# A change to a kernel

A Trainium2 kernel in raw Bass for eight cores. Each change is traced through the code before it is run; then its result is given, and at the end why.

## The inputs

From the reference program:

~~~python
D_MODEL = 1024
BATCH = 8
SEQ = 4096
DEPTH = 1
ATTN_HEAD_DIM = 64
ATTN_PATTERNS = ((128, 1), (512, 4), (2048, 16))
HEADS_PER_PATTERN = 8
N_ATTN_HEADS = HEADS_PER_PATTERN * len(ATTN_PATTERNS)
ATTN_QKV = N_ATTN_HEADS * ATTN_HEAD_DIM
ATTN_OUT = HEADS_PER_PATTERN * ATTN_HEAD_DIM
ATTN_BLOCK = 128
ALIBI_MAX_EXP = 8.0
SSD_EXPAND = 2
SSD_INNER = SSD_EXPAND * D_MODEL
SSD_HEAD_DIM = 64
SSD_HEADS = SSD_INNER // SSD_HEAD_DIM
SSD_STATE = 128
SSD_GROUPS = 4
SSD_CONV = 4
SSD_CHUNK = 128
SSD_CONV_DIM = SSD_INNER + 2 * SSD_GROUPS * SSD_STATE
D_FF = 2816
EPS = 1e-6
IN_COLS = 3 * ATTN_QKV + SSD_INNER + SSD_CONV_DIM + SSD_HEADS + 2 * D_MODEL
kernel_name = "hybrid_dilated_attn_ssd_macaron"
def setup_inputs(seed: int = 0) -> dict:
    key = jax.random.key(seed)
    ks = jax.random.split(key, 24)
    f32 = jnp.float32
    def normal(k, shape, scale):
        return jax.random.normal(k, shape, f32) * scale
    def gain(k, n):
        return 1.0 + 0.02 * jax.random.normal(k, (DEPTH, n), f32)
    dt = jnp.exp(jax.random.uniform(ks[12], (DEPTH, SSD_HEADS), f32,
                                    minval=math.log(1e-3), maxval=math.log(1e-1)))
    return {
        "x": normal(ks[0], (BATCH, SEQ, D_MODEL), 1.0),
        "ffn1_norm": gain(ks[1], D_MODEL),
        "ffn1_w_gate": normal(ks[2], (DEPTH, D_MODEL, D_FF), D_MODEL ** -0.5),
        "ffn1_w_up": normal(ks[3], (DEPTH, D_MODEL, D_FF), D_MODEL ** -0.5),
        "ffn1_w_down": normal(ks[4], (DEPTH, D_FF, D_MODEL), D_FF ** -0.5),
        "mix_norm": gain(ks[5], D_MODEL),
        "w_in": normal(ks[6], (DEPTH, D_MODEL, IN_COLS), D_MODEL ** -0.5),
        "q_norm": gain(ks[7], ATTN_HEAD_DIM),
        "k_norm": gain(ks[8], ATTN_HEAD_DIM),
        "conv_w": normal(ks[9], (DEPTH, SSD_CONV, SSD_CONV_DIM), SSD_CONV ** -0.5),
        "conv_b": normal(ks[10], (DEPTH, SSD_CONV_DIM), 0.02),
        "dt_bias": dt + jnp.log(-jnp.expm1(-dt)),
        "a_log": jnp.log(jax.random.uniform(ks[13], (DEPTH, SSD_HEADS), f32, minval=1.0, maxval=16.0)),
        "d_skip": 1.0 + 0.1 * jax.random.normal(ks[14], (DEPTH, SSD_HEADS), f32),
        "ssd_norm": gain(ks[15], SSD_INNER),
        "w_attn_branch": normal(ks[16], (DEPTH, ATTN_OUT, D_MODEL), ATTN_OUT ** -0.5),
        "w_ssd_branch": normal(ks[17], (DEPTH, SSD_INNER, D_MODEL), SSD_INNER ** -0.5),
        "w_out": normal(ks[18], (DEPTH, D_MODEL, D_MODEL), D_MODEL ** -0.5),
        "ffn2_norm": gain(ks[19], D_MODEL),
        "ffn2_w_gate": normal(ks[20], (DEPTH, D_MODEL, D_FF), D_MODEL ** -0.5),
        "ffn2_w_up": normal(ks[21], (DEPTH, D_MODEL, D_FF), D_MODEL ** -0.5),
        "ffn2_w_down": normal(ks[22], (DEPTH, D_FF, D_MODEL), D_FF ** -0.5),
    }
~~~

## The kernel

This version passes the check below. Parts that the changes do not touch are left out, as marked.

~~~python
import math
from collections import deque
from contextlib import ExitStack
import numpy as np
import concourse.bass as bass
import concourse.mybir as mybir
from concourse.bass_utils import run_bass_kernel_spmd
F32 = mybir.dt.float32
BF16 = mybir.dt.bfloat16
I32 = mybir.dt.int32
AF = mybir.ActivationFunctionType
ALU = mybir.AluOpType
S = 4096
# ... lines 14 to 22 left out
SBUF_LIMIT = 229344
# ... lines 24 to 27 left out
        self.reads = set()
# ... lines 29 to 41 left out
class Unit:
    __slots__ = ("eng", "calls", "preds", "succs", "dur", "lat", "table", "mode", "prio", "idx", "key", "size", "wait", "ready", "ev", "end", "at", "note")
    def __init__(self, eng, prio, idx):
# ... lines 45 to 55 left out
        self.at = 0.0
# ... lines 57 to 96 left out
    def activation(self, out, in_, func, scale=None, bias=None):
        self.call = ("activation", (), {"out": out, "in_": in_, "func": func, "scale": scale, "bias": bias})
        n = elems(out)
        self.dur += 0.2 + n * 0.00084 + (0.09 if bias is not None else 0.0)
        for name, sets in TABLES.items():
            if func == AF_BY_NAME[name]:
                self.table = sets
# ... lines 104 to 113 left out
    def tensor_copy(self, out, in_):
        self.call = ("tensor_copy", (out, in_,), {})
        self.dur += 0.16 + elems(out) * 0.00102
# ... lines 117 to 125 left out
class KB:
# ... lines 127 to 148 left out
    def tile(self, name, shape, dtype, high=False):
        n = 1
        for x in shape[1:]:
            n *= x
        size = (n * (2 if dtype == BF16 else 4) + 31) // 32 * 32
        spans = sorted(b.span for b in self.live)
        if high:
            at = SBUF_LIMIT
            for lo, hi in reversed(spans):
                if at - hi >= size:
                    break
                at = min(at, lo)
            off = at - size
        else:
            off = self.base
            for lo, hi in spans:
                if lo - off >= size:
                    break
                off = max(off, hi)
        assert off >= self.base and off + size <= SBUF_LIMIT, (name, off, size, [(b.name, b.span) for b in self.live])
        self.serial += 1
        t = self.nc.alloc_sbuf_tensor_at(f"{name}_{self.serial}", list(shape), dtype, offset=off)
        b = Buf(name, t)
        b.span = (off, off + size)
        for (lo, hi), trk in self.gone:
            if lo < off + size and off < hi:
                b.trk.reads |= trk.units()
        self.live.append(b)
        return b
    def free(self, *bufs):
        for b in bufs:
            if isinstance(b, (list, tuple)):
                self.free(*b)
            else:
                self.live.remove(b)
                b.dead = True
                self.gone.append((b.span, b.trk))
# ... lines 186 to 191 left out
    def _unit(self, eng):
        u = Unit(eng, self.prio, len(self.units))
        self.units.append(u)
# ... lines 195 to 218 left out
    def op(self, eng, fn, reads=(), writes=(), sig=True):
        if eng != "pe":
            pr = [b for b in reads if b.is_psum]
            if pr:
                writes = list(writes) + [b for b in pr if b not in writes]
            u = self._unit(eng)
        else:
            if self.open is None:
                self.open = self._unit("pe")
            u = self.open
        pr = Probe()
        fn(pr)
        u.dur += pr.dur
        if pr.table is not None:
            u.table = pr.table
        if pr.mode is not None:
            if u.mode is None:
                u.mode = [pr.mode, pr.mode]
            elif u.mode[1] != pr.mode:
                u.dur += 0.1
                u.mode[1] = pr.mode
        u.calls.append(pr.call)
        self._link(u, reads, writes)
        if eng == "pe" and sig and not self.grouped:
            self.open = None
    def dma(self, q, out_buf, out_ap, in_buf, in_ap, key=None, at=0.0):
# ... lines 245 to 247 left out
        u.at = at
# ... lines 249 to 251 left out
        u.calls.append(("dma_start", (), {"out": out_ap, "in_": in_ap}))
# ... lines 253 to 258 left out
    def schedule(self):
        units = self.units
        for u in units:
            u.wait = len(u.preds)
            u.ready = u.at
            for p in u.preds:
                p.succs.append(u)
        free = {e: 0.0 for e in self.engs}
# ... lines 267 to 270 left out
        for u in units:
            if u.wait == 0:
                ready[u.eng].append(u)
# ... lines 274 to 278 left out
        def pick(e):
# ... lines 280 to 282 left out
            now = free[e]
# ... lines 284 to 299 left out
        while len(order) < len(units):
# ... lines 301 to 310 left out
            elif u.at > 0.0:
# ... lines 312 to 317 left out
            free[e] = end
# ... lines 319 to 323 left out
            order.append(u)
            stale.add(e)
            for v in u.succs:
# ... lines 327 to 329 left out
                if v.wait == 0:
                    ready[v.eng].append(v)
# ... lines 332 to 374 left out
def mm(k, out_buf, out_ap, l_buf, l_ap, r_buf, r_ap, start, stop, sig=None):
    reads = (l_buf if isinstance(l_buf, list) else [l_buf]) + (r_buf if isinstance(r_buf, list) else [r_buf])
    k.op("pe", lambda e: e.matmul(out_ap, l_ap, r_ap, start=start, stop=stop), reads=reads, writes=[out_buf],
         sig=stop if sig is None else sig)
# ... lines 379 to 429 left out
class Norm:
    def __init__(self, k, C, nm, ssq):
        self.k, self.C, self.ssq = k, C, ssq
        self.sq = [k.tile(f"{nm}_sq{i}", [128, 512], BF16) for i in range(2)]
        self.lnv = k.tile(nm + "_lnv", [128, 512], F32)
        self.rstd = self.lnv
    def tiles(self):
        return self.sq + [self.lnv]
# ... lines 438 to 440 left out
    def total(self, c):
        sq = self.sq[c % 2]
        mm(self.k, self.ssq, self.ssq[:, :], self.C["ones"], self.C["ones"][:, :], sq, sq[:, :], c == 0, c == 7, sig=True)
    def root(self):
        k, C, ssq, lnv, rstd = self.k, self.C, self.ssq, self.lnv, self.rstd
        k.op("act", lambda e: e.activation(out=lnv[:, :], in_=ssq[:, :], func=AF.Ln, scale=1.0 / 1024, bias=C["eps"][:, 0:1]),
             reads=[ssq, C["eps"]], writes=[lnv])
        k.op("act", lambda e: e.activation(out=rstd[:, :], in_=lnv[:, :], func=AF.Exp, scale=-0.5), reads=[lnv], writes=[rstd])
    def apply(self, X, c, gcol, out_buf, out_ap):
        k, vec, rstd = self.k, self.C["vec"], self.rstd
# ... lines 451 to 453 left out
def gu_items(k, nm, wg, wu, scr, nG, cast_first):
# ... lines 455 to 468 left out
    for G in range(nG):
        for jb in range(11):
            for which in range(2):
                items.append(make(G, jb, which))
    return items
def down_items(k, nm, wd, scr, nG, cast_first):
# ... lines 475 to 486 left out
    for G in range(nG):
        for m in range(8):
            items.append(make(G, m))
    return items
def gate_up(k, H, act, gu, rot, th, s1, side):
    for jb in range(11):
        gt, ut = gu.get(), gu.get()
        for jj in range(2):
# ... lines 495 to 497 left out
            for c in range(8):
                mm(k, pg, pg[:, :], gt, gt[:, c, ms], H, H[:, c, :], c == 0, c == 7)
# ... lines 500 to 505 left out
            for c in range(8):
                mm(k, pu, pu[:, :], ut, ut[:, c, ms], H, H[:, c, :], c == 0, c == 7)
# ... lines 508 to 516 left out
def down(k, X, act, dn, rot, side, after=None):
    for m in range(8):
        dt = dn.get()
        pb = rot()
        for kc in range(22):
            mm(k, pb, pb[:, :], dt, dt[:, kc, :], act, act[:, kc, :], kc == 0, kc == 21)
# ... lines 523 to 532 left out
def ffn1_thread(k, C, W, R):
    xT, xp, x1p, hp_, hbs = W["xT"], W["xp"], W["x1p"], W["hTp"], W["hb"]
# ... lines 535 to 544 left out
    def stat_tasks(X):
        q = []
        for c in range(9):
# ... lines 548 to 552 left out
            q.append(f)
        q.append(nrm.root)
# ... lines 555 to 564 left out
    for G in range(8):
        X = Xs[G % 2]
        Xn = Xs[(G + 1) % 2]
        hb = hbs[G % len(hbs)]
# ... lines 569 to 590 left out
        for c in range(8):
            nrm.apply(X, c, V_NM, hb, hb[:, c, :])
            yield (0.0, 0.5)
        k.dma("pool", hp_[G], hv[:, :, tc], hb, hb[:, :, :])
        W["hready"] = G
def ssd_items(k, W, scr, dg_scr, order):
# ... lines 597 to 623 left out
    for what, tb, g, t in order:
        items.append(weight(tb, g, t) if what == "w" else diag(g, t))
# ... lines 626 to 637 left out
def ssd_tables(k, C, dg_scr, dsk, tmp):
    vec = C["vec"]
    ident = C["ident"]
    for g in range(4):
        for t in range(2):
            tm = tmp[t]
            for q in range((16, 8)[t]):
                col = V_CW + cjof(g, q // 4 + 4 * t) * 4 + q % 4
                k.op("dve", lambda e: e.tensor_scalar(out=tm[:, q * 128:(q + 1) * 128], in0=ident[:, :], scalar1=vec[:, col:col + 1],
                                                      scalar2=None, op0=ALU.mult), reads=[ident, vec], writes=[tm])
            n = (16, 8)[t]
            k.dma("pool", dg_scr[g][t], dg_scr[g][t].t.ap()[:, 0:n * 128], tm, tm[:, 0:n * 128], key="dg_scr")
        for hp in range(4):
            col = V_DSK + 4 * g + hp
            k.op("dve", lambda e: e.tensor_scalar(out=dsk[:, 4 * g + hp, :], in0=ident[:, :], scalar1=vec[:, col:col + 1],
                                                  scalar2=None, op0=ALU.mult), reads=[ident, vec], writes=[dsk])
def ssd_thread(k, C, W, R):
    vec, tri, ident, ones = C["vec"], C["tri"], C["ident"], C["ones"]
    A, PB, PT, PY, PS = R["A"], R["PB"], R["PT"], R["PY"], R["PS"]
    ws = R["ws"]
    rawb, xsT, BT, CT, sz = R["rawb"], R["xsT"], R["BT"], R["CT"], R["sz"]
    xdt, xdd, Btok, CBm, ar, Ea, Eb, Cp = R["xdt"], R["xdd"], R["Btok"], R["CBm"], R["ar"], R["Ea"], R["Eb"], R["Cp"]
    S32, Sbf, yv, yb, dsk, tail = R["S32"], R["Sbf"], R["yv"], R["yb"], R["dsk"], R["tail"]
    lnv, rsy = R["lnv"], R["rsy"]
    dt_, acs, dsb, cdb = R["dt"], R["acs"], R["dsb"], R["cdb"]
    xb, ab, at, wdt = R["xb"], R["ab"], R["at"], R["wdt"]
    acsE = R["acsE"]
    dtb_row, nega = R["dtb_row"], R["nega"]
    acs_d, eac_d, ynp = W["acs_d"], W["eac_d"], W["ynp"]
    ynv = W["ynT"].t.ap().rearrange("(j p) t -> p j t", p=128)
    its = [(tb, g) for tb in range(8) for g in range(4)]
    cnt = {"a": 0, "e": 0, "s": 0}
    def abank():
        cnt["a"] += 1
        return A[cnt["a"] % len(A)]
    def prep(tb):
        hb = W["hb"][tb % len(W["hb"])]
# ... lines 675 to 681 stand in the diff
        k.op("dve", lambda e: e.tensor_tensor(out=xb[:, :, :], in0=pd[:, 0:128].rearrange("p (c h) -> p c h", c=4),
                                              in1=b3(dtb_row[:, :], [128, 4, 32], 1), op=ALU.add),
             reads=[pd, dtb_row], writes=[xb])
        yield (2.0, 1.0)
        k.op("dve", lambda e: e.scalar_tensor_tensor(out=ab[:, :, :], in0=xb[:, :, :], scalar=-1.0, in1=xb[:, :, :],
                                                     op0=ALU.mult, op1=ALU.max), reads=[xb], writes=[ab])
        k.op("act", lambda e: e.activation(out=ab[:, :, :], in_=ab[:, :, :], func=AF.Exp, scale=-1.0), reads=[ab], writes=[ab])
        k.op("act", lambda e: e.activation(out=ab[:, :, :], in_=ab[:, :, :], func=AF.Ln, bias=1.0), reads=[ab], writes=[ab])
        yield (0.0, 3.0)
        k.op("dve", lambda e: e.scalar_tensor_tensor(out=d_[:, :, :], in0=xb[:, :, :], scalar=0.0, in1=ab[:, :, :],
                                                     op0=ALU.max, op1=ALU.add), reads=[xb, ab], writes=[d_])
# ... lines 693 to 702 stand in the diff
        k.op("dve", lambda e: e.tensor_copy(fl(a_), pc[:, 0:128]), reads=[pc], writes=[a_])
        k.op("act", lambda e: e.activation(out=fl(c_), in_=pc[:, 128:256], func=AF.Exp), reads=[pc], writes=[c_])
        k.op("dve", lambda e: e.tensor_tensor(out=fl(s_), in0=pc[:, 128:256], in1=fl(a_), op=ALU.subtract),
             reads=[pc, a_], writes=[s_])
        k.op("act", lambda e: e.activation(out=acsE[:, :], in_=lnv[0:32, :], func=AF.Exp), reads=[lnv], writes=[acsE])
        k.op("act", lambda e: e.activation(out=s_[:, :, :], in_=s_[:, :, :], func=AF.Exp), reads=[s_], writes=[s_])
        for buf, sb in ((acs_d, lnv), (eac_d, acsE)):
            o = bass.AP(buf[b].t, 0, [[128, 32], [32 * 128, 4], [1, 128]])
            k.dma("pool", buf[b], o, sb, sb[0:32, :].rearrange("p (c l) -> p c l", c=4))
        yield 2.0
    def row(buf, tb, g, c):
        return bass.AP(buf[tb % 2].t, (c * 32 + 8 * g) * 128, [[0, 128], [1, 1024]])
    def load_ar(i, c):
        tb, g = its[i]
        a = ar[cnt["e"] % len(ar)]
        cnt["e"] += 1
        k.dma("sp", a, a[:, :, :].rearrange("p h l -> p (h l)"), acs_d[tb % 2], row(acs_d, tb, g, c))
        return a
    def decay(i, c, a):
        tb, g = its[i]
        ac = acs[tb % 2]
        k.op("dve", lambda e: e.tensor_tensor(out=a[:, :, :], in0=a[:, :, :], in1=b3(ac[:, c, 8 * g:8 * g + 8], [128, 8, 128], 2),
                                              op=ALU.subtract), reads=[a, ac], writes=[a])
        k.op("dve", lambda e: e.tensor_scalar(out=a[:, :, :], in0=a[:, :, :], scalar1=0.0, scalar2=None, op0=ALU.min),
             reads=[a], writes=[a])
        E = Eb[c]
        k.op("act", lambda e: e.activation(out=E[:, :, :], in_=a[:, :, :], func=AF.Exp), reads=[a], writes=[E])
    def proj(i, js):
        tb, g = its[i]
        hb = W["hb"][tb % len(W["hb"])]
        for j in js:
            if j in (0, 2, 4):
                cnt["w"] = ws.get()
            wt = cnt["w"]
            wv = wt[:, :].rearrange("p (c m) -> p c m", c=8)
            o = (j % 2) * 128
            pj = abank()
            for c in range(8):
                mm(k, pj, pj[:, :], wt, wv[:, c, o:o + 128], hb, hb[:, c, :], c == 0, c == 7)
            k.op("act", lambda e: e.activation(out=rawb[:, j, 3:515], in_=pj[:, :], func=AF.Copy), reads=[pj], writes=[rawb])
            if j % 2 == 1:
                ws.done()
            if j == 5:
# ... lines 746 to 751 left out
    def conv(i):
        tb, g = its[i]
        for j in range(6):
# ... lines 755 to 759 left out
            pj = abank()
            for kk in range(4):
                mm(k, pj, pj[:, :], dg, dg[:, (q0 + kk) * 128:(q0 + kk + 1) * 128], rawb, rawb[:, j, kk:kk + 512], kk == 0, kk == 3)
# ... lines 763 to 773 left out
    def zproj(i):
        tb, g = its[i]
        hb = W["hb"][tb % len(W["hb"])]
        for j in range(4):
# ... lines 778 to 780 left out
            wv = wt[:, :].rearrange("p (c m) -> p c m", c=8)
            o = (j % 2) * 128
            pj = abank()
            for c in range(8):
                mm(k, pj, pj[:, :], wt, wv[:, c, o:o + 128], hb, hb[:, c, :], c == 0, c == 7)
# ... lines 786 to 789 left out
    def front(i, c):
# ... lines 791 to 801 left out
        mm(k, PB, PB[:, 320:448], BT, BT[:, cs], CT, CT[:, cs], True, True)
# ... lines 803 to 805 left out
        k.op("act", lambda e: e.activation(out=bt[:, :], in_=PT[:, 512:640], func=AF.Copy), reads=[PB], writes=[bt])
        k.op("dve", lambda e: e.tensor_tensor(out=cb[:, :], in0=PB[:, 320:448], in1=tri[:, :], op=ALU.mult),
             reads=[PB, tri], writes=[cb])
# ... lines 809 to 817 left out
    def back(i, c):
# ... lines 819 to 824 left out
        v8 = lambda ap: ap.rearrange("p (h q) -> p h q", h=8)
        S_ = S32[g]
        if gc > 0:
            sb = Sbf[cnt["s"] % len(Sbf)]
            cnt["s"] += 1
            k.op("act", lambda e: e.activation(out=sb[:, :], in_=S_[:, :], func=AF.Copy), reads=[S_], writes=[sb])
        if gc < 31:
            mm(k, PS, PS[:, :], bt, bt[:, :], xx, xx[:, :], True, True)
        k.group()
        for hp in range(4):
            oc = slice(hp * 128, (hp + 1) * 128)
            for hh in range(2):
                orow = slice(64 * hh, 64 * hh + 64)
                mm(k, PY, PY[orow, oc], dsk, dsk[:, 4 * g + hp, orow], xsT, xsT[:, hp, cs], True, False)
            for hh in range(2):
                h = 2 * hp + hh
                orow = slice(64 * hh, 64 * hh + 64)
                mm(k, PY, PY[orow, oc], x, x[:, h * 64:(h + 1) * 64], E, E[:, h, :], False, gc == 0)
            if gc > 0:
                for hh in range(2):
                    h = 2 * hp + hh
                    orow = slice(64 * hh, 64 * hh + 64)
                    mm(k, PY, PY[orow, oc], sb, sb[:, h * 64:(h + 1) * 64], cp, cp[:, h, :], False, True)
        k.endgroup()
        if gc < 31:
            if gc == 0:
                k.op("dve", lambda e: e.tensor_copy(S_[:, :], PS[:, :]), reads=[PS], writes=[S_])
            else:
                k.op("dve", lambda e: e.tensor_tensor(out=v8(S_[:, :]), in0=v8(S_[:, :]), in1=b3(cdb[b][:, c, hs8], [128, 8, 64], 2),
                                                      op=ALU.mult), reads=[S_, cdb[b]], writes=[S_])
                k.op("dve", lambda e: e.tensor_tensor(out=S_[:, :], in0=S_[:, :], in1=PS[:, :], op=ALU.add),
                     reads=[S_, PS], writes=[S_])
        k.op("dve", lambda e: e.tensor_tensor(out=yv[:, :, cs], in0=PY[:, :].rearrange("p (h l) -> p h l", h=4),
                                              in1=sz[:, :, cs], op=ALU.mult), reads=[PY, sz], writes=[yv])
    def norm(i):
        tb, g = its[i]
# ... lines 861 to 867 stand in the diff
             reads=[pn, C["eps"]], writes=[lnv])
        k.op("act", lambda e: e.activation(out=rsy[:, :], in_=lnv[:, :], func=AF.Exp, scale=-0.5), reads=[lnv], writes=[rsy])
        for hp in range(4):
            col = V_SSN + 4 * g + hp
            k.op("dve", lambda e: e.scalar_tensor_tensor(out=yb[:, hp, :], in0=yv[:, hp, :], scalar=vec[:, col:col + 1],
                                                         in1=rsy[:, :], op0=ALU.mult, op1=ALU.mult),
                 reads=[yv, vec, rsy], writes=[yb])
        k.dma("pool", ynp[tb], ynv[:, 4 * g:4 * g + 4, tb * 512:(tb + 1) * 512], yb, yb[:, :, :])
        yield 4 * MMN
    yield lambda: W["hready"] >= 0
    ws.prime()
    yield from prep(0)
    a0 = load_ar(0, 0)
    a1 = load_ar(0, 1)
    yield from proj(0, range(6))
    for c in range(4):
        decay(0, c, (a0, a1)[c % 2])
        if c < 2:
            a = load_ar(0, c + 2)
            a0, a1 = (a, a1) if c == 0 else (a0, a)
        yield (0.0, 3.0)
    n = len(its)
    for i, (tb, g) in enumerate(its):
        nxt = i + 1 < n
        if nxt and its[i + 1][0] != tb:
            yield lambda: W["hready"] >= tb + 1
            yield from prep(tb + 1)
        yield from conv(i)
        yield (0.0, 1.0)
        front(i, 0)
        yield 0.4
        if nxt:
            al = [load_ar(i + 1, 0), load_ar(i + 1, 1)]
        yield from zproj(i)
        for c in range(4):
            if c < 3:
                front(i, c + 1)
                yield (0.4, 1.0)
            back(i, c)
            yield 1.1
            if nxt:
                if c < 3:
                    yield from proj(i + 1, (2 * c, 2 * c + 1))
                decay(i + 1, c, al[c])
                if c < 2:
                    al.append(load_ar(i + 1, c + 2))
                yield (0.0, 0.5)
        if g == 3:
            W["hfree"] = tb
        yield from norm(i)
def attn_phase(k, C, P, W):
    vec = C["vec"]
    w_in = W["w_in"]
    winv = w_in.t.ap().rearrange("(c p) m -> p c m", p=128)
    oTv = W["oT"].t.ap().rearrange("(j p) t -> p j t", p=128)
    hv = W["hT_d"].t.ap().rearrange("(c p) t -> p c t", p=128)
    ps = C["psall"]
    hT = k.tile("hT", [128, 8, S], BF16)
# ... lines 926 to 940 stand in the diff
    pTs = [k.tile(f"a_pT{i}", [128, 2, 2, 256], BF16, high=True) for i in range(4)]
    acc = k.tile("acc", [128, 2, S], F32, high=True)
    ob = k.tile("a_ob", [128, S], BF16, high=True)
    rec = k.tile("a_rec", [128, 512], F32, high=True)
    for b in range(8):
        tc = slice(b * 512, (b + 1) * 512)
        k.dma("sp", hTb[b], hT[:, :, tc], W["hTp"][b], hv[:, :, tc])
    for i in range(2):
        k.op("dve", lambda e: e.memset(qss[i][:, S:S + 128], 0.0), writes=[qss[i]])
    sc_b = [P[0], P[1]]
    scv = ps[:, 0:2, :]
    u_b = [P[2], P[3]]
    uv = ps[:, 2:4, :]
    pqk = [P[4], P[5]]
    pss = P[6]
    pv = P[7]
    units = [(p, g) for p in range(ATT[0]) for g in range(ATT[1])]
    nu = len(units)
    def head(u):
        p, g = units[u]
        return 8 * g + 2 * p
    def load(u):
        hA = head(u)
        for off, w in ((QOFF, wqs[u % 2]), (KOFF, wks[u % 2]), (VOFF, wvs[u % 2])):
            k.dma("pool", w, w[:, :, :], w_in, winv[:, :, off + hA * 64:off + hA * 64 + 128])
    def bias(u):
        E = Es[u % 2]
        d = (1, 4, 16)[units[u][1]]
        for hh in range(2):
            sc = -(2.0 ** (-8.0 * (head(u) + hh + 1) / 24.0)) * d
            k.op("act", lambda e: e.activation(out=E[:, hh, :], in_=R2[:, :], func=AF.Exp, scale=sc), reads=[R2], writes=[E])
    def proj(u, tb, which):
        w = (wqs, wks)[which][u % 2]
        pq = pqk[which]
        sq_ = sqa[which]
        tc = slice(tb * 512, tb * 512 + 512)
        for c in range(8):
            mm(k, pq, pq[:, :], w, w[:, c, :], hTb[tb], hT[:, c, tc], c == 0, c == 7)
        k.op("act", lambda e: e.activation(out=sq_[:, :], in_=pq[:, :], func=AF.Square), reads=[pq], writes=[sq_])
    def norm(u, tb, which):
        d = (1, 4, 16)[units[u][1]]
        pq = pqk[which]
        sq_ = sqa[which]
        rs_ = rsq[which]
        dstb = (qss, kss)[which][u % 2]
        gcol = (V_GQ, V_GK)[which]
        nn = 512 // d
        mm(k, pss, pss[:, :], C["bd"], C["bd"][:, :], sq_, sq_[:, :], True, True)
        k.op("act", lambda e: e.activation(out=lnq[:, :], in_=pss[:, :], func=AF.Ln, scale=1.0 / 64,
                                           bias=C["eps"][:, 0:1]), reads=[pss, C["eps"]], writes=[lnq])
        k.op("act", lambda e: e.activation(out=rs_[:, :], in_=lnq[:, :], func=AF.Exp, scale=-0.5), reads=[lnq], writes=[rs_])
        if d == 1:
            o, a, b = dstb[:, tb * 512:tb * 512 + 512], pq[:, :], rs_[:, :]
        else:
            o = dstb[:, 0:S].rearrange("p (r i) -> p r i", r=d)[:, :, tb * nn:(tb + 1) * nn]
            a = pq[:, :].rearrange("p (i r) -> p r i", r=d)
            b = rs_[:, :].rearrange("p (i r) -> p r i", r=d)
        k.op("dve", lambda e: e.scalar_tensor_tensor(out=o, in0=a, scalar=vec[:, gcol:gcol + 1], in1=b,
                                                     op0=ALU.mult, op1=ALU.mult), reads=[pq, vec, rs_], writes=[dstb])
    def vproj(u, s, half):
        d = (1, 4, 16)[units[u][1]]
        per = S // d // 128
        wv = wvs[u % 2]
        for q in (2 * half, 2 * half + 1):
            n = 4 * s + q
            r, b = n // per, n % per
            t0 = r + d * b * 128
            hb = hTb[t0 // 512:(t0 + d * 127) // 512 + 1]
            for c in range(8):
# ... lines 1010 to 1017 stand in the diff
        for b in range(2):
            kb = (2 * t + b) * 128
            for hh in range(2):
                rows = slice(64 * hh, 64 * hh + 64)
                mm(k, sc_b[hh], sc_b[hh][:, b * 256:(b + 1) * 256], ks, ks[rows, kb:kb + 128], qs, qs[rows, kb:kb + 256],
                   True, True)
        k.endgroup()
    def probs(u, t):
        ex, pt, E = exs[t % 2], pTs[t % 4], Es[u % 2]
        k.op("act", lambda e: e.activation(out=ex[:, :, :, :], in_=scv.rearrange("p h (b q) -> p h b q", b=2), func=AF.Exp),
             reads=sc_b, writes=[ex])
        k.op("dve", lambda e: e.tensor_tensor(out=pt[:, :, :, :], in0=ex[:, :, :, :],
                                              in1=E[:, :, :].unsqueeze(2).broadcast_to([128, 2, 2, 256]), op=ALU.mult),
             reads=[ex, E], writes=[pt])
    def weigh(u, s):
        g = units[u][1]
        d = (1, 4, 16)[g]
        per = S // d // 128
        vs = vss[u % 2]
        k.group()
        for q in range(4):
            n = 4 * s + q
            oc = slice(q * 128, (q + 1) * 128)
            srcs = [(n, 0)] + ([(n - 1, 128)] if n % per else [])
            for i, (kb, c0) in enumerate(srcs):
                pt = pTs[(kb // 2) % 4]
                for hh in range(2):
                    orow = slice(64 * hh, 64 * hh + 64)
                    mm(k, u_b[0], u_b[0][orow, oc], vs, vs[:, kb, orow], pt, pt[:, hh, kb % 2, c0:c0 + 128],
                       i == 0, i == len(srcs) - 1)
            for i, (kb, c0) in enumerate(srcs):
                pt = pTs[(kb // 2) % 4]
                for hh in range(2):
                    orow = slice(64 * hh, 64 * hh + 64)
                    mm(k, u_b[1], u_b[1][orow, oc], C["ones"], C["ones"][:, 0:64], pt, pt[:, hh, kb % 2, c0:c0 + 128],
# ... lines 1053 to 1104 left out
    k.free(wqs, wks, wvs, qss, kss, sqa, lnq, rsq, R2, Es)
    for b in hTb:
        hT.trk.reads |= b.trk.units()
    k.free(hT)
    def rest():
# ... lines 1110 to 1112 left out
        k.free(acc, ob, rec, exs, pTs, vss)
    return rest
def alibi_table(k):
# ... lines 1116 to 1127 left out
    k.free(r2i)
    return R2
def cast_tasks(k, W):
# ... lines 1131 to 1134 left out
    def add(dst, lo, n, w, src, m):
        o = dst.t.ap()[:, lo * m:(lo + n) * m].rearrange("p (c m) -> p c m", c=n)
        def f(at):
            k.dma("pool", dst, o, w, src, key="cast", at=at)
        tasks.append(f)
# ... lines 1140 to 1155 left out
def merge_thread(k, C, W, R):
# ... lines 1157 to 1191 left out
    for G in range(8):
# ... lines 1193 to 1195 left out
        for m in range(8):
# ... lines 1197 to 1200 left out
            for w, pg in ((0, pga), (1, pgs)):
                for c in range(8):
                    mm(k, pg, pg[:, :], gt, gv[:, 8 * w + c, :], h, h[:, c, :], c == 0, c == 7)
# ... lines 1204 to 1210 left out
            for c in range(16):
                mm(k, ps_, ps_[:, :], bt, bv[:, 4 + c, :], y, y[:, c, :], c == 0, c == 15)
# ... lines 1213 to 1215 left out
            for c in range(4):
                mm(k, pa, pa[:, :], bt, bv[:, c, :], o_, o_[:, c, :], c == 0, c == 3)
# ... lines 1218 to 1229 left out
        for m in range(8):
            po = rot()
            for c in range(8):
                mm(k, po, po[:, :], wout, wout[:, c, m * 128:(m + 1) * 128], merged, merged[:, c, :], c == 0, c == 7)
# ... lines 1234 to 1240 left out
        nrm.lnv = nrm.rstd = nrm.alt[G % 2]
# ... lines 1242 to 1248 left out
def ffn2_thread(k, C, W, R):
# ... lines 1250 to 1270 left out
def build():
    nc = bass.Bass("TRN2", target_bir_lowering=False)
    with ExitStack() as stack:
        k = KB(nc, stack)
        W = {}
        W["xT"] = k.dram("xT", [D, S], F32, "ExternalInput")
# ... lines 1277 to 1287 left out
        W["outT"] = k.dram("outT", [D, S], F32, "ExternalOutput")
        W["x1T"] = k.dram("x1T", [D, S], F32)
        W["hT_d"] = k.dram("hT", [D, S], BF16)
        W["oT"] = k.dram("oT", [512, S], BF16)
        W["ynT"] = k.dram("ynT", [2048, S], BF16)
# ... lines 1293 to 1302 left out
        W["d2_scr"] = [k.dram(f"d2_{m}", [128, 22 * 128], BF16) for m in range(8)]
        W["mg_scr"] = [k.dram(f"mg_{m}", [128, 2048], BF16) for m in range(8)]
        W["mb_scr"] = [k.dram(f"mb_{m}", [128, 2560], BF16) for m in range(8)]
        s_scr = [[k.dram(f"s_{g}_{t}", [128, 2048], BF16) for t in range(5)] for g in range(4)]
        dg_scr = [[k.dram(f"dg_{g}_{t}", [128, 2048], BF16) for t in range(2)] for g in range(4)]
        W["hready"] = -1
        W["hfree"] = -1
        W["x2ready"] = -1
        W["x2norm"] = -1
        W["x_done"] = -1
        psall = stack.enter_context(nc.psum_tensor("ps", [128, 8, 512], F32))
        P = [Buf(f"ps{i}", psall[:, i, :], is_psum=True) for i in range(8)]
        C = {"psall": psall}
        ones = k.tile("ones_bf", [128, 128], BF16)
        k.op("dve", lambda e: e.memset(ones[:, :], 1.0), writes=[ones])
        C["ones"] = ones
        epsb = k.tile("eps_c", [128, 1], F32)
        k.op("dve", lambda e: e.memset(epsb[:, :], EPS), writes=[epsb])
        C["eps"] = epsb
        vec = k.tile("vec", [128, NV], F32)
        C["vec"] = vec
        k.dma("pool", vec, vec[:, :], vecs, vecs.t.ap())
        def consts(identf):
            k.op("dve", lambda e: e.memset(bd[:, :], 0.0), writes=[bd])
            k.op("dve", lambda e: e.memset(bd[0:64, 0:64], 1.0), writes=[bd])
            k.op("dve", lambda e: e.memset(bd[64:128, 64:128], 1.0), writes=[bd])
            k.op("dve", lambda e: e.memset(onesf[:, :], 1.0), writes=[onesf])
            k.op("pool", lambda e: e.memset(identf[:, :], 0.0), writes=[identf])
            k.op("pool", lambda e: e.affine_select(out=identf[:, :], in_=identf[:, :], pattern=[[-1, 128]],
                                                   compare_op=ALU.not_equal, fill=1.0, base=0, channel_multiplier=1),
                 reads=[identf], writes=[identf])
            k.op("dve", lambda e: e.tensor_copy(ident[:, :], identf[:, :]), reads=[identf], writes=[ident])
            k.op("pool", lambda e: e.memset(tri[:, :], 1.0), writes=[tri])
            k.op("pool", lambda e: e.affine_select(out=tri[:, :], in_=tri[:, :], pattern=[[1, 128]],
                                                   compare_op=ALU.is_ge, fill=0.0, base=0, channel_multiplier=-1),
                 reads=[tri], writes=[tri])
# ... lines 1339 to 1344 stand in the diff
             "act": k.tile("f_act", [128, 22, 512], BF16),
             "th": [k.tile("f_th", [128, 512], F32)],
             "s1": [k.tile(f"f_s1{i}", [128, 512], BF16) for i in range(2)],
             "nrm": Norm(k, C, "f", P[7]), "rot": [P[5], P[6]]}
        gus = [k.tile(f"f_gu{i}", [128, 8, 256], BF16) for i in range(4)]
        dns = [k.tile(f"f_dw{i}", [128, 22, 128], BF16) for i in range(2)]
# ... lines 1351 to 1358 stand in the diff
             "xdt": [hi(f"xdt{i}", [128, 512], BF16) for i in range(2)],
             "xdd": [hi(f"xdtd{i}", [128, 512], BF16) for i in range(2)],
             "Btok": [hi(f"Btok{i}", [128, 128], BF16) for i in range(2)],
             "CBm": [hi(f"CBm{i}", [128, 128], BF16) for i in range(2)],
             "ar": [hi(f"acsrow{i}", [128, 8, 128], F32) for i in range(2)],
             "Ea": [hi(f"Eacs{i}", [128, 8, 128], BF16) for i in range(2)],
             "Eb": [hi(f"Eb{i}", [128, 8, 128], BF16) for i in range(4)],
             "Cp": [hi(f"Cp{i}", [128, 8, 128], BF16) for i in range(2)],
             "S32": [hi(f"S32{i}", [128, 512], F32) for i in range(4)],
             "Sbf": [hi("Sbf", [128, 512], BF16)],
             "yv": hi("yv", [128, 4, 512], F32), "yb": hi("ynb", [128, 4, 512], BF16),
             "dsk": hi("dsk", [128, 16, 128], BF16), "tail": hi("tail", [128, 4, 6, 3], BF16),
             "lnv": hi("lny", [128, 512], F32)}
        for n, dt in (("dt", F32), ("acs", F32), ("dsb", F32), ("cdb", F32)):
            Z[n] = [hi(f"{n}{i}", [128, 4, 32], dt) for i in range(2)]
        for n in ("xb", "ab", "at"):
            Z[n] = hi("p_" + n, [128, 4, 32], F32)
        Z["wdt"] = hi("wdt", [128, 8, 32], BF16)
        Z["acsE"] = hi("acsE", [32, 512], BF16)
        Z["dtb_row"] = hi("dtb_row", [128, 32], F32)
        Z["nega"] = hi("nega_row", [128, 32], F32)
        Z["rsy"] = Z["lnv"]
        wsl = [hi(f"sw{i}", [128, 2048], BF16) for i in range(3)]
        Z["A"] = [P[0], P[1]]
        Z["PB"] = P[2]
        Z["PT"] = Buf("pst", psall[:, 2, :].bitcast(BF16), trk=P[2].trk, is_psum=True)
        Z["PY"], Z["PS"] = P[3], P[4]
        Z["ws"] = Stream(k, wsl, ssd_items(k, W, s_scr, dg_scr, ssd_order()))
        def early():
            consts(Buf("identf", Z["xb"][:, :, :].rearrange("p c h -> p (c h)"), trk=Z["xb"].trk))
            winv = W["w_in"].t.ap().rearrange("(c p) m -> p c m", p=128)
            k.dma("pool", Z["wdt"], Z["wdt"][:, :, :], W["w_in"], winv[:, :, DTOFF:DTOFF + 32])
            k.dma("pool", Z["dtb_row"], Z["dtb_row"][:, :], dtb_d, dtb_d.t.ap().partition_broadcast(128))
            k.dma("pool", Z["nega"], Z["nega"][:, :], alog_d, alog_d.t.ap().partition_broadcast(128))
            ng = Z["nega"]
            k.op("act", lambda e: e.activation(out=ng[:, :], in_=ng[:, :], func=AF.Exp), reads=[ng], writes=[ng])
            k.op("dve", lambda e: e.tensor_scalar(out=ng[:, :], in0=ng[:, :], scalar1=-1.0, scalar2=None, op0=ALU.mult),
                 reads=[ng], writes=[ng])
        W["early"] = early
        casts = cast_tasks(k, W)
        def ffn1_all():
            yield from ffn1_thread(k, C, W, F)
            k.free(F["X"], F["H"], F["act"], F["th"], F["s1"], F["nrm"].tiles(), gus, dns)
        def ssd_all():
            yield lambda: ident.trk.last_w is not None
            ssd_tables(k, C, dg_scr, Z["dsk"], wsl)
            yield from ssd_thread(k, C, W, Z)
        build.used = k.used()
        record(k, [(ffn1_all(), 2), (ssd_all(), 1)])
        k.prio = 5
# ... lines 1409 to 1415 stand in the diff
        W["attn_rest"] = attn_phase(k, C, P, W)
        build.used2 = k.used()
        M = {"X": [k.tile(f"m_x{i}", [128, 8, 512], F32) for i in range(3)],
             "hm": [k.tile("m_h", [128, 8, 512], BF16)],
             "yn": [k.tile("yng", [128, 16, 512], BF16)],
             "og": [k.tile("og", [128, 4, 512], BF16)],
             "merged": None}
        mgs = [k.tile(f"m_wg{i}", [128, 2048], BF16) for i in range(3)]
        mbs = [k.tile(f"m_wb{i}", [128, 2560], BF16) for i in range(3)]
        def simple(slots, scrs, n):
            items = []
            for _ in range(8):
                for sc in scrs:
                    items.append((lambda slot, sc=sc: k.dma("sp", slot, slot[:, :], sc, sc.t.ap()), None))
            return Stream(k, slots, items)
        M["mg"] = simple(mgs, W["mg_scr"], 8)
        M["mb"] = simple(mbs, W["mb_scr"], 8)
        M["wout"] = k.tile("wout", [128, 8, 1024], BF16)
        M["tg"] = [k.tile(f"m_tg{i}", [128, 512], F32) for i in range(2)]
        M["t12"] = [k.tile(f"m_t{i}", [128, 512], F32) for i in range(2)]
        M["mrot"] = P[0:5]
        M["frot"] = P[5:7]
        rest = W["attn_rest"]
        def r():
            rest()
            M["merged"] = k.tile("merged", [128, 8, 512], BF16)
            M["nrm2"] = Norm(k, C, "f2", P[7])
            M["nrm2"].alt = [M["nrm2"].lnv, k.tile("f2_lnvb", [128, 512], F32)]
            M["H"] = k.tile("f2_h", [128, 8, 512], BF16)
            M["act"] = k.tile("f2_act", [128, 22, 512], BF16)
            M["th"] = [k.tile(f"f2_th{i}", [128, 512], F32) for i in range(2)]
            M["s1"] = [k.tile(f"f2_s1{i}", [128, 512], BF16) for i in range(2)]
            g2 = [k.tile(f"f2_gu{i}", [128, 8, 256], BF16) for i in range(4)]
            d2 = [k.tile(f"f2_dw{i}", [128, 22, 128], BF16) for i in range(2)]
            M["gu2"] = Stream(k, g2, gu_items(k, "f2", W["w_g2"], W["w_u2"], W["gu2_scr"], 8, False))
            M["dn2"] = Stream(k, d2, down_items(k, "f2", W["w_d2"], W["d2_scr"], 8, False))
            build.used3 = k.used()
        W["attn_rest"] = r
        def ffn2_all():
            yield lambda: W["x2ready"] >= 0
            yield from ffn2_thread(k, C, W, M)
        record(k, [(merge_thread(k, C, W, M), 4), (ffn2_all(), 4.5)])
# ... lines 1458 to 1463 left out
def prep_inputs(inputs):
# ... lines 1465 to 1467 left out
    pc = lambda v: f(v).reshape(-1, 128).T
    vec[:, V_N1:V_N1 + 8] = pc(inputs["ffn1_norm"][0])
    vec[:, V_NM:V_NM + 8] = pc(inputs["mix_norm"][0])
    vec[:, V_N2:V_N2 + 8] = pc(inputs["ffn2_norm"][0])
# ... lines 1472 to 1475 left out
    vec[:, V_CB:V_CB + 24] = pc(inputs["conv_b"][0])
    vec[:, V_DSK:V_DSK + 16] = pc(np.repeat(f(inputs["d_skip"][0]), 64))
    vec[:, V_SSN:V_SSN + 16] = pc(inputs["ssd_norm"][0])
# ... lines 1479 to 1485 left out
    for b in range(x.shape[0]):
        m = dict(shared)
        m["xT"] = np.ascontiguousarray(x[b].T)
        in_maps.append(m)
# ... lines 1490 to 1499 left out
~~~

## The check

Each version is built for the chip and then run in the instruction-level simulator with its race detector on. The run must end, and the outputs must be finite and agree with the reference within bounds. A version can fail by a data race, a semaphore race, a deadlock, NaN or inf, wrong values, a read of memory that it has not written, or a refusal by the build. The simulator fills memory that was never written with NaN and refuses most reads of bytes that still belong to an earlier tile.

## Change 1, to the kernel above

~~~diff
--- before.py
+++ after.py
@@ -675,7 +675,7 @@
         b = tb % 2
         d_, a_, s_, c_ = dt_[b], acs[b], dsb[b], cdb[b]
         fl = lambda t: t[:, :, :].rearrange("p c h -> p (c h)")
-        pd = abank()
+        pd = PS
         for c in range(4):
             for kc in range(8):
                 mm(k, pd, pd[:, c * 32:c * 32 + 32], hb, hb[:, kc, c * 128:(c + 1) * 128], wdt, wdt[:, kc, :], kc == 0, kc == 7)
@@ -693,10 +693,10 @@
         k.op("dve", lambda e: e.tensor_tensor(out=at[:, :, :], in0=d_[:, :, :], in1=b3(nega[:, :], [128, 4, 32], 1),
                                               op=ALU.mult), reads=[d_, nega], writes=[at])
         yield (0.0, 1.5)
-        pc = abank()
+        pc = PS
         mm(k, pc, pc[:, 0:128], tri, tri[:, :], at, fl(at), True, True)
         mm(k, pc, pc[:, 128:256], C["onesf"], C["onesf"][:, :], at, fl(at), True, True)
-        pr = abank()
+        pr = PS
         for c in range(4):
             mm(k, pr, pr[0:32, c * 128:(c + 1) * 128], at, at[:, c, :], tri, tri[:, :], True, True)
         k.op("act", lambda e: e.activation(out=lnv[0:32, :], in_=pr[0:32, :], func=AF.Copy), reads=[pr], writes=[lnv])
@@ -861,7 +861,7 @@
         for hp in range(4):
             k.op("act", lambda e: e.activation(out=yb[:, hp, :], in_=yv[:, hp, :], func=AF.Square), reads=[yv], writes=[yb])
         yield (0.0, 2.0)
-        pn = abank()
+        pn = PS
         for hp in range(4):
             mm(k, pn, pn[:, :], ones, ones[:, :], yb, yb[:, hp, :], hp == 0, hp == 3)
         k.op("act", lambda e: e.activation(out=lnv[:, :], in_=pn[:, :], func=AF.Ln, scale=1.0 / 512, bias=C["eps"][:, 0:1]),
@@ -926,15 +926,19 @@
     hTb = [Buf(f"hTb{i}", hT.t) for i in range(8)]
     for b in hTb:
         b.trk.reads = set(hT.trk.reads)
-    wqs = [k.tile(f"wq{i}", [128, 8, 128], BF16) for i in range(2)]
-    wks = [k.tile(f"wk{i}", [128, 8, 128], BF16) for i in range(2)]
-    wvs = [k.tile(f"wv{i}", [128, 8, 128], BF16) for i in range(2)]
-    qss = [k.tile(f"qs{i}", [128, S + 128], BF16) for i in range(2)]
-    kss = [k.tile(f"ks{i}", [128, S], BF16) for i in range(2)]
-    vss = [k.tile(f"vs{i}", [128, 32, 128], BF16, high=True) for i in range(2)]
+    wtile = lambda n, i: k.tile(f"{n}{i}", [128, 8, 128], BF16)
+    qtile = lambda i: k.tile(f"qs{i}", [128, S + 128], BF16)
+    ktile = lambda i: k.tile(f"ks{i}", [128, S], BF16)
+    wqs, wks, wvs, qss, kss = [wtile("wq", 0)], [wtile("wk", 0)], [wtile("wv", 0)], [qtile(0)], [ktile(0)]
     sqa = [k.tile(f"a_sq{i}", [128, 512], BF16) for i in range(2)]
     lnq = k.tile("a_ln", [128, 512], F32)
     rsq = [k.tile(f"a_rs{i}", [128, 512], F32) for i in range(2)]
+    wqs.append(wtile("wq", 1))
+    wks.append(wtile("wk", 1))
+    wvs.append(wtile("wv", 1))
+    vss = [k.tile(f"vs{i}", [128, 32, 128], BF16, high=True) for i in range(2)]
+    qss.append(qtile(1))
+    kss.append(ktile(1))
     R2 = alibi_table(k)
     Es = [k.tile(f"a_E{i}", [128, 2, 256], F32) for i in range(2)]
     exs = [k.tile(f"a_ex{i}", [128, 2, 2, 256], F32, high=True) for i in range(2)]
@@ -1010,8 +1014,8 @@
                 mm(k, pv, pv[:, q * 128:(q + 1) * 128], hb, hT[:, c, t0:t0 + d * 127 + 1:d], wv, wv[:, c, :], c == 0, c == 7)
     def vout(u, s):
         vs = vss[u % 2]
-        k.op("act", lambda e: e.activation(out=vs[:, 4 * s:4 * s + 4, :], in_=pv[:, :].rearrange("p (b v) -> p b v", b=4),
-                                           func=AF.Copy), reads=[pv], writes=[vs])
+        k.op("dve", lambda e: e.tensor_copy(vs[:, 4 * s:4 * s + 4, :], pv[:, :].rearrange("p (b v) -> p b v", b=4)),
+             reads=[pv], writes=[vs])
     def scores(u, t):
         qs, ks = qss[u % 2], kss[u % 2]
         k.group()
@@ -1339,6 +1343,8 @@
             k.op("dve", lambda e: e.tensor_scalar(out=vec[:, V_GQ:V_GQ + 1], in0=vec[:, V_GQ:V_GQ + 1], scalar1=0.125,
                                                   scalar2=None, op0=ALU.mult), reads=[vec], writes=[vec])
         bd = C["bd"] = k.tile("bd_bf", [128, 128], BF16)
+        tri = C["tri"] = k.tile("tri_f", [128, 128], F32)
+        onesf = C["onesf"] = k.tile("ones_f", [128, 128], F32)
         ident = C["ident"] = k.tile("ident_bf", [128, 128], BF16)
         F = {"X": [k.tile(f"f_xg{i}", [128, 8, 512], F32) for i in range(2)],
              "H": k.tile("f_h", [128, 8, 512], BF16),
@@ -1351,8 +1357,6 @@
         F["gu"] = Stream(k, gus, gu_items(k, "f1", W["w_g1"], W["w_u1"], gu1_scr, 8, True))
         F["dn"] = Stream(k, dns, down_items(k, "f1", W["w_d1"], d1_scr, 8, True))
         hi = lambda *a: k.tile(*a, high=True)
-        tri = C["tri"] = hi("tri_f", [128, 128], F32)
-        onesf = C["onesf"] = hi("ones_f", [128, 128], F32)
         W["hb"] = [hi(f"hb{i}", [128, 8, 512], BF16) for i in range(2)]
         Z = {"rawb": hi("rawb", [128, 6, 515], BF16), "xsT": hi("xsT", [128, 4, 512], BF16),
              "BT": hi("BT", [128, 512], BF16), "CT": hi("CT", [128, 512], BF16), "sz": hi("sz", [128, 4, 512], BF16),
@@ -1409,7 +1413,7 @@
         for n, f in enumerate(casts):
             f(400.0 + 20.0 * n)
         k.prio = 3
-        k.free(W["hb"], tri, onesf, wsl)
+        k.free(W["hb"], wsl)
         for n, v in Z.items():
             if n not in ("A", "PB", "PT", "PY", "PS", "ws", "rsy"):
                 k.free(v)
~~~

### Trace

1. The diff, in its order.
 - Hunk 1: `pd` in `prep` moves from `abank()` (`A`, banks 0/1) to `PS` (bank 4).
 - Hunk 2: `pc` and `pr` in `prep` both move to `PS`.
 - Hunk 3: `pn` in `norm` moves to `PS`.
 - Hunk 4: attention tiles `wqs`, `wks`, `wvs`, `qss`, `kss`, `vss` keep their sizes and change allocation order.
 - Hunk 5: `vout` goes from an ACT copy to a DVE `tensor_copy` out of `pv`.
 - Hunks 6, 7: `tri` and `onesf` become low tiles beside `bd`.
 - Hunk 8: `tri` and `onesf` are no longer freed before attention.

2. `pd = PS`. In `prep(0)` the four `c` trips write `pd[:, c*32:c*32+32]`, columns 0 to 127, eight matmuls each. The consumer is `in0=pd[:, 0:128]...` with `reads=[pd, dtb_row], writes=[xb]`, recorded before the next yield. Could `back` overwrite bank 4 first? `back` belongs to the same generator, and its `mm(k, PS, PS[:, :], ...)` is recorded outside that stretch. For tb=1 the previous `back(3, 3)` is recorded before `norm(3)`, and `prep(1)` comes later, and its reads of `PS` into `S_` go through `reads=[S_, PS]`, which `op` adds to the writes of a PSUM buffer. Since `PS` is one `Buf`, the dependencies are visible. The `pd` use closes.

3. `pc = PS`, then `pr = PS`. The recorded sequence is:
 - `mm(k, pc, pc[:, 0:128], tri, ..., at, ...)`: 128 partitions, columns 0 to 127, position l by (c, h).
 - `mm(k, pc, pc[:, 128:256], C["onesf"], ...)`: 128 partitions, columns 128 to 255, chunk totals.
 - `mm(k, pr, pr[0:32, c * 128:(c + 1) * 128], at, at[:, c, :], tri, ...)` for c = 0..3: partitions 0 to 31, columns 0-127, 128-255, 256-383, 384-511.
 - ACT copies `pr[0:32, :]` into `lnv[0:32, :]`.
 - Only then `tensor_copy(fl(a_), pc[:, 0:128])`, `activation(out=fl(c_), in_=pc[:, 128:256], func=AF.Exp)` and the subtract `in0=pc[:, 128:256]`.

 Does the third group hit bytes that the later three reads need? Before the change `abank()` alternated two banks, so `pc` and `pr` differed. Now both names are the same object and the same address. Trip c=0 overwrites partitions 0-31, columns 0-127 of `pc`; trip c=1 overwrites partitions 0-31, columns 128-255. These matmuls have `start=True`, so they overwrite rather than add; the Trainium skill's PSUM page states that a `first_mm` matmul overwrites the elements it writes.

4. Could the schedule happen to place the readers of `pc` before the `pr` matmuls? No order of recording allows it: the readers are recorded after the writes of the same `Buf`, so they read after them. The matmuls run on one engine, and the TensorE page states that MATMULs start and complete in program order. Even the ACT read of `pr` counts as a write of `PS` for the ordering. So no race is visible here; the replacement is ordered, and therefore certain.

5. The values in hand. For partition p < 32 the cell `a_[p, c, h]` should be the cumulative sum at position p of chunk c for head h. It now holds `pr[p, 32c+h]`, the cumulative sum for head p of chunk 0 at position 32c+h. For p = 0, c = 3, h = 31 the right value is one step of head 31 in chunk 3; what is stored is head 0 summed over all 128 positions of chunk 0. `c_` gets `exp` of chunk 1 cumulative sums instead of chunk totals, and `s_` gets chunk 1 minus chunk 0 for head p. Partitions 32 to 127 stay right. The same happens in every `prep`, tb = 0 to 7.

6. Who consumes the wrong cells? `decay` subtracts `ac[:, c, 8g:8g+8]` and clamps with `ALU.min` at 0, so `Eb` stays at most 1 but is wrong for a quarter of the source positions. `cdb` multiplies the state `S_`. `dsb` is the `s_` table, whose reader stands in left-out lines of `front`. All reach `PY`, `yv`, then `ynp` and the branch output. The error is not small: decays of wrong heads and positions.

7. Does it stay finite? `s_` is now exp of a difference of two sums of the same sign, which can be positive. With a_log up to log 16 and dt bias near 0.1 a head may have steps around 1 with similar spread; over 128 steps the difference has a spread of about 10 to 20. exp(20) is about 5e8 and exp(40) about 2e17, both finite in bf16 and fp32. `AF.Square` into bf16 `yb` would overflow only for `yv` above about 1.8e19, an exponent near 44. That is possible for an extreme head but not shown; `cdb` and `acsE` come from sums that are not positive, so they stay at most 1. Ordinarily the result is finite and wrong.

8. `pn = PS` in `norm`. The four matmuls fill 512 columns and ACT reads them with `reads=[pn, C["eps"]]`. The next writer of `PS` is recorded later and waits through the tracker. Closes.

9. `vout`. VectorE reads fp32 PSUM and writes bf16 SBUF; the PSUM page allows VectorE reads of PSUM. Shape is [128, 4, 128] on both sides, and `reads=[pv], writes=[vs]` keep the order with `vproj` and `weigh`. Legal.

10. Attention tiles. Each list ends with two entries before any use: `wqs.append(wtile("wq", 1))` and its fellows precede `load` and the memset loop `for i in range(2)` over `qss`. Shapes are unchanged, and `tile` inherits reads from `gone` spans. `hTb` still copies `hT.trk.reads` before this block. Closes.

11. `tri` and `onesf`. They are 512 bytes each, moved from high to low, so the first phase's sum does not change. The names exist before `early` calls `consts`, which writes them by memset and `affine_select`. Being kept alive adds 1024 bytes to the later phases. For the last phase, `M` low tiles come to 130,048 bytes and those of `r()` to 78,848, 208,896 together; the shown constants with the two tables are near 2,560 (vec about 736). That is 211,456 plus `base`, against 229,344. The value of `base` is in left-out lines; 17,888 bytes remain for it, and even a 16,384-byte base would fit. No refusal is shown.

12. Weighing. Hunks 1, 3, 4, 5, 6, 7 and 8 show no fault. Hunk 2 destroys partitions 0 to 31 of `pc` before its three readers, certainly, in each of the eight `prep` calls, with orderly dependencies and written memory. The forecast is finite wrong values; an overflow in the squares is the lesser possibility.

Verdict before the run: it gives wrong values (chance of passing: 2 in 100).

### Result

The version was refused by the build.

~~~text
AssertionError: Valid range for Ln on the Scalar Engine is [-1.8446744073709552e19, 1.8446744073709552e19], got 3.4562332e19
~~~

## Trying a fix

Step 3 found this fault. The 3.4562332e19 given to `Ln` is likely the scaled mean square in `norm`, the growth that step 7 allowed. Since `pr` needs all 512 columns of `PS`, a repair has to finish the three `pc` reads before the `pr` matmuls.

~~~diff
--- before.py
+++ after.py
@@ -697,12 +697,12 @@
         mm(k, pc, pc[:, 0:128], tri, tri[:, :], at, fl(at), True, True)
         mm(k, pc, pc[:, 128:256], C["onesf"], C["onesf"][:, :], at, fl(at), True, True)
+        k.op("dve", lambda e: e.tensor_copy(fl(a_), pc[:, 0:128]), reads=[pc], writes=[a_])
+        k.op("act", lambda e: e.activation(out=fl(c_), in_=pc[:, 128:256], func=AF.Exp), reads=[pc], writes=[c_])
+        k.op("dve", lambda e: e.tensor_tensor(out=fl(s_), in0=pc[:, 128:256], in1=fl(a_), op=ALU.subtract),
+             reads=[pc, a_], writes=[s_])
         pr = PS
         for c in range(4):
             mm(k, pr, pr[0:32, c * 128:(c + 1) * 128], at, at[:, c, :], tri, tri[:, :], True, True)
         k.op("act", lambda e: e.activation(out=lnv[0:32, :], in_=pr[0:32, :], func=AF.Copy), reads=[pr], writes=[lnv])
-        k.op("dve", lambda e: e.tensor_copy(fl(a_), pc[:, 0:128]), reads=[pc], writes=[a_])
-        k.op("act", lambda e: e.activation(out=fl(c_), in_=pc[:, 128:256], func=AF.Exp), reads=[pc], writes=[c_])
-        k.op("dve", lambda e: e.tensor_tensor(out=fl(s_), in0=pc[:, 128:256], in1=fl(a_), op=ALU.subtract),
-             reads=[pc, a_], writes=[s_])
         k.op("act", lambda e: e.activation(out=acsE[:, :], in_=lnv[0:32, :], func=AF.Exp), reads=[lnv], writes=[acsE])
         k.op("act", lambda e: e.activation(out=s_[:, :, :], in_=s_[:, :, :], func=AF.Exp), reads=[s_], writes=[s_])
~~~

The copy into `a_`, the exponential into `c_` and the subtract into `s_` now precede the `pr` matmuls in recorded order, and all name the one `PS` buffer, so the tracker makes the overwrite wait. `at` is unchanged in between, and `lnv` is still filled before `acsE` and the DMA. No tile or byte is added. The remaining risk is a second fault in the attention phase, which the abort may have hidden; its shapes and dependencies look sound. Chance of passing: 93 in 100.

The patched version passed the check.

The patched version passed in the simulator and was not run on a chip. The run confirms the cure but does not show which `Ln` got the reported value. The try's "has to finish the three `pc` reads" is too strong: `pr = abank()` would also part the two, but gives back that line of the change. The patch cures the fault and gives up only overlap of the `pr` matmuls with those reads.

## Why change 1 failed

The rule that decides the case is that a `start=True` matmul replaces the elements it names; the Trainium skill's PSUM page supplies it. Before change 1 two successive `abank()` calls gave `pc` and `pr` the two banks of `A`, and that protected the late reads. The `Ln` in `prep` takes 1 plus an exponential of at most 1, so it cannot have met the limit.

On a chip. This version was not run there; by the PSUM page the `start=True` matmuls into `pr` would overwrite partitions 0 to 31 of `pc` there too. The build refuses this version, so no program exists and nothing reaches a chip.

The trace in hindsight. Steps 3 to 5 found the overwrite correctly; step 7 went wrong on how it shows. It asked only whether `AF.Square` overflows ("`yv` above about 1.8e19, an exponent near 44") and took anything smaller as finite and wrong. It did not take the `Ln` in `norm` as a consumer with an input range; step 8 quoted its `reads=[pn, C["eps"]]` for ordering only. Step 7 also took a "dt bias near 0.1": in the printed inputs it is `dt` that reaches 0.1, and the bias `dt + log(-expm1(-dt))` is then about -2.25.

Step 2 has a false order too, without effect on its conclusion. The loop runs `yield from prep(tb + 1)` at the top of the iteration with g = 3, before `conv(i)`. So `prep(1)` is recorded after `back(2, 3)` and `norm(2)` and before `back(3, 0)`, not after `norm(3)`. The tracker on `PS` orders these uses all the same.

The `Ln` limit is reached far earlier than an overflow of the squares. If the reported value is the scaled mean, the sum of squares is about 1.8e22, and one `yv` near 1.3e11 supplies it, an exponent near 26. Unscaled, about 5.9e9 suffices, an exponent near 22. Step 7's own exp(40), about 2e17, lies well past both.

The printed code shows both ends of the path: a difference of either sign into `AF.Exp`, and later a square and an `AF.Ln`. The reader of `dsb` between them stands in left-out lines of `front`, so the path remains likely, not shown.

To carry over. When two PSUM names are folded onto one bank, list the reads of the first that are recorded after the writes of the second, and see whether the two name the same partitions and columns. Where they do, follow the wrong values through each exponential and square to any `Ln`, whose input limit may be met before a comparison with the reference.
